# A change to a kernel

A Trainium2 kernel in raw Bass. Each change is traced through the code before it is run; then its result is given, and at the end why.

## The inputs

From the reference program:

~~~python
D_MODEL = 1024
BATCH = 1
SEQ = 256
DEPTH = 2
N_META = 16
N_HEADS = 16
N_KV_HEADS = 4
HEAD_DIM = 64
GQA_GROUP = N_HEADS // N_KV_HEADS
WINDOW = 128
BLOCK = 128
FRONT_PAD = (-N_META) % BLOCK
POOL_WINDOWS = (2, 4, 8, 16)
N_POOL_GROUPS = len(POOL_WINDOWS)
POOL_GROUP_DIM = D_MODEL // 8
POOL_DIM = N_POOL_GROUPS * POOL_GROUP_DIM
Q_DIM = N_HEADS * HEAD_DIM
KV_DIM = N_KV_HEADS * HEAD_DIM
IN_COLS = POOL_DIM + Q_DIM + 2 * KV_DIM + 2 * D_MODEL
SPLITS = [POOL_DIM, POOL_DIM + Q_DIM, POOL_DIM + Q_DIM + KV_DIM,
          POOL_DIM + Q_DIM + 2 * KV_DIM, POOL_DIM + Q_DIM + 2 * KV_DIM + D_MODEL]
D_FF = ((8 * D_MODEL // 3 + 127) // 128) * 128
RMS_EPS = 1e-6
NEG_INF = -1e30
FFN1_PRE, FFN1_POST, MIX_PRE, MIX_POST, FFN2_PRE, FFN2_POST = range(6)
kernel_name = "hybrid_pool_swa_gated_macaron"
_drawn_inputs = setup_inputs
def setup_inputs(seed: int = 0) -> dict:
    key = jax.random.key(seed)
    ks = jax.random.split(key, 13)
    nrm = lambda k, shape, fan_in: jax.random.normal(k, shape, jnp.float32) * (fan_in ** -0.5)
    x = jax.random.normal(ks[0], (BATCH, SEQ, D_MODEL), jnp.float32)
    meta_tokens = jax.random.normal(ks[1], (N_META, D_MODEL), jnp.float32)
    norm_g = 1.0 + 0.05 * jax.random.normal(ks[2], (DEPTH, 6, D_MODEL), jnp.float32)
    ffn_w_in = nrm(ks[3], (DEPTH, 2, D_MODEL, 2 * D_FF), D_MODEL)
    ffn_w_out = nrm(ks[4], (DEPTH, 2, D_FF, D_MODEL), D_FF)
    w_in = nrm(ks[5], (DEPTH, D_MODEL, IN_COLS), D_MODEL)
    pool_w_grp = nrm(ks[6], (DEPTH, N_POOL_GROUPS, POOL_GROUP_DIM, POOL_GROUP_DIM), POOL_GROUP_DIM)
    pool_scale = 1.0 + 0.05 * jax.random.normal(ks[7], (DEPTH, POOL_DIM), jnp.float32)
    w_pool_proj = nrm(ks[8], (DEPTH, POOL_DIM, D_MODEL), POOL_DIM)
    sinks = 0.5 * jax.random.normal(ks[9], (DEPTH, N_HEADS), jnp.float32)
    w_attn_proj = nrm(ks[10], (DEPTH, Q_DIM, D_MODEL), Q_DIM)
    w_o = nrm(ks[11], (DEPTH, D_MODEL, D_MODEL), D_MODEL)
    return {"x": x, "meta_tokens": meta_tokens, "norm_g": norm_g,
            "ffn_w_in": ffn_w_in, "ffn_w_out": ffn_w_out, "w_in": w_in,
            "pool_w_grp": pool_w_grp, "pool_scale": pool_scale,
            "w_pool_proj": w_pool_proj, "sinks": sinks,
            "w_attn_proj": w_attn_proj, "w_o": w_o}
def setup_inputs(seed=0):
    import zlib
    import numpy as np
    out = dict(_drawn_inputs(seed))
    spreads = {}
    factors = {'sinks': 5.523}
    for name, (base, spread) in spreads.items():
        noise = np.random.default_rng([zlib.crc32(name.encode()), seed]).standard_normal(out[name].shape)
        drawn = base * np.exp(spread * noise) if base else spread * noise
        out[name] = __import__('jax').numpy.asarray(drawn.astype(out[name].dtype))
    for name, factor in factors.items():
        out[name] = (out[name] * factor).astype(out[name].dtype)
    return out
~~~

## The kernel

This version passes the check below. Parts that the changes do not touch are left out, as marked.

~~~python
from contextlib import ExitStack
import numpy as np
import concourse.bass as bass
from concourse import mybir
F32 = mybir.dt.float32
F32R = mybir.dt.float32r
ALU = mybir.AluOpType
ACT = mybir.ActivationFunctionType
AX_X = mybir.AxisListType.X
ds = bass.ds
P = 128
D = 1024
SEQ = 256
META = 16
T = META + SEQ
DEPTH = 2
HEADS, KV_HEADS, DH = 16, 4, 64
# ... lines 18 to 21 left out
Q_DIM = HEADS * DH
KV_DIM = KV_HEADS * DH
# ... lines 24 to 26 left out
KD = D // P
# ... lines 28 to 32 left out
B1, B2 = slice(META, META + P), slice(META + P, T)
# ... lines 34 to 67 left out
OPEN_K = (slice(0, 1), slice(1, 2), slice(2, 4), slice(4, 6), slice(6, 8))
# ... lines 69 to 71 left out
FOURTH = (slice(0, KD // 2), slice(KD // 2, KD))
# ... lines 73 to 82 left out
def slopes():
    return [2.0 ** (-8.0 * (h + 1) / HEADS) for h in range(HEADS)]
def head_at(i):
    tile, side = divmod(i, 2)
    group, t = divmod(tile, 4)
    return 8 * group + 4 * side + t
def kv_at(i):
    tile, side = divmod(i, 2)
    return 2 * (tile // 4) + side
def open_order(piece):
    return (0, 2, 1) if OPEN_K[piece].stop == OPEN_K[piece].start + 1 else (0, 1, 2)
def unit_k(u):
    for first in U_FFN_OUT:
        if first <= u < first + N_OUT:
            return OUT_K[(u - first) % 4]
# ... lines 98 to 103 left out
def landed_at(u, layer, more=0):
    upto = sum(unit_dmas(v) for v in range(u % RING, u + 1, RING))
    return (layer * SLOT_DMAS[u % RING] + upto + more) * 16
def trunk(nc, x_columns, norm_columns, norm_g, ffn_w_in, ffn_w_out, w_in, pool_w_grp, w_pool_proj,
          sinks, w_attn_proj, w_o, geometry, out):
    with ExitStack() as ctx:
        def sb(name, shape, dt=F32):
            return ctx.enter_context(nc.sbuf_tensor(name, shape, dt))
        def sem(name):
            return ctx.enter_context(nc.semaphore(name))
# ... lines 114 to 127 left out
        half = sb("half", [P, 4])
# ... lines 129 to 135 left out
        sums = sb("sums", [P, 4])
        ssq = sb("ssq", [P, 2])
        ident = sb("ident", [P, P])
        ones = sb("ones", [P, 1])
        zeros = sb("zeros", [P, 1], F32R)
        g_all = sb("g_all", [P, DEPTH * NORMS * KD + DEPTH * GROUPS])
        g_cur = sb("g_cur", [P, NORMS * KD])
        half_g = sb("half_g", [P, KD])
        g_next = sb("g_next", [P, KD])
        g_out = sb("g_out", [P, 3 * KD])
        scale_cur = sb("scale_cur", [P, GROUPS])
        sink_all = sb("sink_all", [P, DEPTH * HEADS])
        sink_cur = sb("sink_cur", [P, HEADS])
        minus_sink = sb("minus_sink", [P, HEADS])
        geo = sb("geo", [P, BAND + META + GROUPS * PAD + KD])
        minus_distance = geo[:, 0:BAND]
        q_scale = geo[:, BAND + META + GROUPS * PAD:]
        causal0 = geo[0:META, BAND:BAND + META]
        ramp = geo[:, BAND + META:BAND + META + GROUPS * PAD].rearrange("p (g t) -> p g t", g=GROUPS)
        def end_of(item, at):
            name, shape, dt, start = item
            return at + -(-int(np.prod(shape[1:])) * 4 // 32) * 32
        def start_of(item, at):
            return at if item[3] is None else at + (item[3] - at) % LINE
        def extent(items, at):
            for item in items:
                at = end_of(item, start_of(item, at))
            return at
        ffn_items = [("hid_hi", [P, KF, ROW], F32R, START), ("hid_lo", [P, KF, ROW], F32R, START),
# ... lines 165 to 177 stand in the diff
        def place(items):
            at, placed = base, {}
            for item in items:
                name, shape, dt, start = item
                at = start_of(item, at)
                placed[name] = (nc.alloc_sbuf_tensor_at(name, shape, dt, offset=at), at)
                at = end_of(item, at)
            return placed
        ffn_placed, mix_placed = place(ffn_items), place(mix_items)
        hid_hi_rows, hid_lo_rows = (ffn_placed[name][0] for name in ("hid_hi", "hid_lo"))
        gate_r, silu, up_r, hid_f = (ffn_placed[name][0] for name in ("gate_r", "silu", "up_r", "hid_f"))
        kT, v_tok, v_meta, v_pair, gates, pool_u = (mix_placed[name][0] for name in (
            "kT", "v_tok", "v_meta", "v_pair", "gates", "pool_u"))
        z_hi, z_lo, o_hi = (mix_placed[name][0][:, :, 0:T] for name in ("z_hi", "z_lo", "o_hi"))
        o_lo = mix_placed["o_lo"][0][:, :, O_SHIFT:O_SHIFT + T]
        s_buf, pT, pT_meta, stats = (mix_placed[name][0] for name in ("s", "pT", "pT_meta", "stats"))
        s0_at = mix_placed["o_hi"][1] + 2 * O_ROW * 4
        s0 = nc.alloc_sbuf_tensor_at("s0", [32, HEADS, 32], F32, offset=s0_at)
        stats0 = nc.alloc_sbuf_tensor_at("stats0", [META, 4, HEADS], F32, offset=s0_at + HEADS * 32 * 4)
        w_grp = nc.alloc_sbuf_tensor_at("w_grp", [P, GROUPS, P], F32, offset=mix_placed["o_lo"][1] + 5 * O_ROW * 4)
        h0_scaled = r
        win = tmp
        vT_pair = tmp[:, :, 0:P]
        p_meta = acc
        p0T = sq[0:32].rearrange("p a t -> p (a t)")[:, 0:HEADS * 32].rearrange("p (h k) -> p h k", h=HEADS)
# ... lines 203 to 208 left out
        bank = [ctx.enter_context(nc.psum_tensor(f"bank{b}", [P, 512], F32)) for b in range(8)]
        score_bank = (bank[2], bank[3])
        pT_bank, pTm_bank, o_bank, small = bank[4], bank[5], bank[6], bank[7]
        warm, first_warm = o_bank, bank[2]
# ... lines 213 to 254 left out
        early_scaled = sem("early_scaled")
        early_sum = sem("early_sum")
        first_spread = sem("first_spread")
        t_first = sem("t_first")
        xhi_first = sem("xhi_first")
        silu_done = sem("silu_done")
        hf_ready = sem("hf_ready")
        hid_hi_ready = sem("hid_hi_ready")
        hid_ready = sem("hid_ready")
        v_spread = sem("v_spread")
        v_turned = sem("v_turned")
        v_ready = sem("v_ready")
        s0_done = sem("s0_done")
        s0_step = sem("s0_step")
        s0_exp = sem("s0_exp")
        score_done = sem("score_done")
        biased = sem("biased")
        sinks_set = sem("sinks_set")
        exp_done = sem("exp_done")
        den_ready = sem("den_ready")
        inv_ready = sem("inv_ready")
        p_ready = sem("p_ready")
        pT_done = sem("pT_done")
        pT_ready = sem("pT_ready")
        pT_cut = sem("pT_cut")
        banded = sem("banded")
        o_done = sem("o_done")
        o_meta_done = sem("o_meta_done")
        o_meta_ready = sem("o_meta_ready")
        ohi_ready = sem("ohi_ready")
        olo_ready = sem("olo_ready")
        tanh_done = sem("tanh_done")
        win_step = sem("win_step")
        win_done = sem("win_done")
        mixed_ready = sem("mixed_ready")
        grp_done = sem("grp_done")
        zhi_ready = sem("zhi_ready")
        zlo_ready = sem("zlo_ready")
        merged = sem("merged")
        h_turned = sem("h_turned")
        h_tok_ready = sem("h_tok_ready")
        y_tok_done = sem("y_tok_done")
        sums_done = sem("sums_done")
        ssq_ready = sem("ssq_ready")
        root_tok = sem("root_tok")
        end_step = sem("end_step")
        yg_ready = sem("yg_ready")
        out_ready = sem("out_ready")
        def split_parts(u, pieces=1, l=0):
            s, n = u % RING, unit_k(u) * UW
            if token_major(l, 1) and u >= U_FFN_OUT[1]:
                n = END_K[(u - U_FFN_OUT[1]) % 6] * HALF_D
            if not U_Q <= u < U_POOL:
                cuts = [n // pieces * i for i in range(pieces + 1)]
                return [(raw[:, s, a:b], w_hi[:, s, a:b], w_lo[:, s, a:b]) for a, b in zip(cuts, cuts[1:])]
            from_raw = raw[:, s, :].rearrange("p (k s t c) -> p t k s c", s=2, t=2, c=DH)
            to_hi, to_lo = (w[:, s, :].rearrange("p (k t s c) -> p t k s c", s=2, t=2, c=DH) for w in (w_hi, w_lo))
# ... lines 312 to 314 left out
        def open_parts(u, k):
            c = slice(k.start * UW, k.stop * UW)
# ... lines 317 to 321 left out
        def x_of(l, stage):
            return [rows[:, :, at:at + T] for rows, at in zip((x_hi_rows, x_lo_rows), X_SHIFT[l][stage])]
        def hid_of(l, f):
            return [rows[:, :, at:at + T] for rows, at in zip((hid_hi_rows, hid_lo_rows), HID_SHIFT[l][f])]
# ... lines 326 to 328 left out
        def _(sp):
# ... lines 330 to 333 left out
            def open_weights(piece):
                k = OPEN_K[piece]
                if k.stop == k.start + 1:
                    kk = slice(k.start * UW, k.stop * UW)
# ... lines 338 to 348 left out
            for half, k in enumerate(FOURTH):
                sp.dma_start(raw[:, 3, :].rearrange("p (k c) -> p k c", c=UW)[:, k, :], first_w[:, k, FF + UW:FF + 2 * UW]
                             ).then_inc((fourth_raw, raw_landed[3])[half], 16)
# ... lines 352 to 357 left out
            def ffn_loads(l, f):
# ... lines 359 to 361 left out
                if l + f == 0:
# ... lines 363 to 365 left out
                    sp.dma_start(sink_all[:, :], sinks.rearrange("(o l) h -> o (l h)", o=1).to_broadcast([P, DEPTH * HEADS])
# ... lines 367 to 391 left out
            for l in range(DEPTH):
# ... lines 393 to 395 left out
                v0, g0 = k0 + KV_DIM, k0 + 2 * KV_DIM
                for u in range(U_K, U_PP):
# ... lines 398 to 402 left out
                    if U_Q <= u < U_POOL:
                        c = q0 + (8 * ((u - U_Q) // 2) + 2 * ((u - U_Q) % 2)) * DH
                        to = raw[:, u % RING, :].rearrange("p (k s c) -> p k s c", s=2, c=P)
                        for side in range(2):
                            load(u, w[:, :, c + side * 4 * DH:c + side * 4 * DH + P], to[:, :, side, :])
# ... lines 408 to 416 left out
                for m in range(4):
# ... lines 418 to 420 left out
                    for g in range(2):
                        for side in range(2):
                            load(u, wa[g, side, :, :, m * UW:(m + 1) * UW], to[side * DH:(side + 1) * DH, g])
# ... lines 424 to 428 left out
            for b in range(2):
                for n in range(2):
                    c = slice(n * HALF_D, (n + 1) * HALF_D)
# ... lines 432 to 435 left out
        def _(pe):
# ... lines 437 to 461 left out
            def deep_three(u, l, q, x_at, starts, banks):
# ... lines 463 to 466 left out
                def high(c, k, first, end):
                    w = weights(u + c // 2, k, c % 2)
                    cols = slice(max(starts[c // 2], first), end)
                    pe.matmul(bank[banks[c]][:, cols], w[0], x_hi[:, k, cols], start=k == 0 and c >= CUT_TILES, stop=False)
                    pe.matmul(bank[banks[c]][:, cols], w[1], x_hi[:, k, cols], start=False, stop=False)
# ... lines 472 to 553 left out
            def unit(u, l, t, banks, lag, nk, a_hi, a_lo, more=0, more_t=0, t0=0, between=None, fresh=False):
                unit_split(u, l, more)
                for mt in range(2):
                    if mt == 1 and between is not None:
                        between()
                    if mt == 1 or not fresh:
                        tile_free(t + mt, l, lag, more_t)
                    unit_tile(u, l, mt, banks[mt], nk, a_hi, a_lo, t0)
            def sum_part(q, l, part):
# ... lines 563 to 570 left out
                for b, (first, size) in enumerate(blocks(q, l)):
                    if 0 < part == SUM_PARTS[q] - 1 and b == 1:
                        pe.wait_ge(sq_done, (n + 1) * KD)
                    last = pe.matmul(small[:, S_SUM + b:S_SUM + b + 1], src[:, first:first + size], ones[:, 0:1],
                                     start=(part == 0 and b == 0), stop=(part == SUM_PARTS[q] - 1),
                                     skip_group_check=True)
# ... lines 577 to 589 left out
            def spread_rms(q, l):
                pe.wait_ge(rt_ready, l * NORMS + q + 1)
                if q % 2 == 1:
                    first, n = blocks(q, l)[0]
                    pe.transpose(bank[SPREAD_BANK][:, 0:n], rt[0:n, 0:1].to_broadcast([n, P]),
                                 ident[0:n, 0:n]).then_inc(first_spread, 1)
                for b, (first, n) in enumerate(blocks(q, l)):
                    last = pe.transpose(small[:, S_BC + first:S_BC + first + n], rt[0:n, b:b + 1].to_broadcast([n, P]),
                                        ident[0:n, 0:n])
# ... lines 599 to 603 left out
            def ffn(f, l, t0=0):
# ... lines 605 to 613 left out
                for j, (banks, lag) in enumerate(in_turn):
# ... lines 615 to 618 left out
                    unit(u0 + 2 + j, l, tile0 + 4 + 2 * j, banks, lag, KD, x_hi, x_lo, t0=t0, fresh=j == 1 and l + f > 0)
# ... lines 620 to 625 left out
                for u in range(N_OUT):
                    pair, j = u // 4 % 2, u % 4
                    unit_split(u0 + u, l)
                    pe.wait_ge(hid_ready, l * 2 * KF + f * KF + OUT_K0[j] + OUT_K[j])
                    for mt in range(2):
                        if j == 0:
                            tile_free(tile0 + u // 4 * 2 + mt, l, 4)
                        for k in range(OUT_K[j]):
                            kk = OUT_K0[j] + k
                            last = products(bank[2 * pair + mt], weights(u0 + u, k, mt), hid_hi[:, kk, :],
# ... lines 636 to 645 left out
            def turn_h(i):
# ... lines 647 to 651 left out
                for j in range(4):
                    last = pe.transpose(bank[6 + i % 2][:, j * P:(j + 1) * P], h[:, 4 * half_d + j, (B1, B2)[b]], ident[:, :])
                last.then_inc(h_turned, 1)
            def end_out(l):
                hid_hi, hid_lo = hid_of(l, 1)
                u0 = U_FFN_OUT[1]
                for n in range(2):
                    banks = END_BANKS[n]
                    for g, (k0, nk) in enumerate(zip(END_K0, END_K)):
# ... lines 661 to 668 left out
                        def tile(k, b):
                            cols = slice(META + b * P, META + (b + 1) * P)
                            w = [t[:, s, (k - k0) * HALF_D:(k - k0 + 1) * HALF_D] for t in (w_hi, w_lo)]
                            ps = bank[banks[b]]
                            pe.matmul(ps[:, :], hid_hi[:, k, cols], w[0], start=k == 0, stop=False)
                            pe.matmul(ps[:, :], hid_hi[:, k, cols], w[1], start=False, stop=False)
                            return pe.matmul(ps[:, :], hid_lo[:, k, cols], w[0], start=False, stop=k == KF - 1)
                        if last_unit:
                            for b in range(2):
                                for k in range(k0, k0 + nk):
                                    last = tile(k, b)
                                last.then_inc((y_tok_done, unit_done)[b], 1)
                        else:
                            for k in range(k0, k0 + nk):
                                for b in range(2):
                                    last = tile(k, b)
                            last.then_inc(unit_done, 1)
                        if n == 0 and g < 4:
                            turn_h(g)
            def turn_v(l):
                for j in range(2):
                    for b, blk in enumerate((B1, B2)):
                        pe.transpose(pT_bank[:, b * KV_DIM + j * P:b * KV_DIM + (j + 1) * P], vT[:, j, blk], ident[:, :])
                if meta_queries(l):
                    for j in range(2):
# ... lines 694 to 701 stand in the diff
            def scores0(l):
                for i in range(HEADS):
                    last = pe.matmul((o_bank, small)[i % 2][0:META, i // 2 * META:(i // 2 + 1) * META], qT[rows(i), i // 2, 0:META],
                                     kT[rows(i), i // 8, 0:META], start=True, stop=True)
                last.then_inc(s0_done, 1)
            def scores(c, l):
                if c >= 1:
                    pe.wait_ge(biased, l * HEADS + 2 * c)
                for i in (2 * c, 2 * c + 1):
                    pe.matmul(score_bank[i % 2][:, 0:T], qT[rows(i), c, B2], kT[rows(i), i // 8, 0:T], start=True,
                              stop=True)
                for i in (2 * c, 2 * c + 1):
                    pe.matmul(score_bank[i % 2][:, T:BAND], qT[rows(i), c, B1], kT[rows(i), i // 8, 0:META + P],
                              start=True, stop=True).then_inc(score_done, 1)
            def turn_p(i, l):
                pe.wait_ge(p_ready, l * HEADS + i + 1)
                if i >= 1:
                    pe.wait_ge(pT_ready, l * HEADS + i)
                s = s_buf[:, i % 3, :]
                pe.transpose(pT_bank[:, 0:P], s[:, T + META:BAND], ident[:, :])
# ... lines 722 to 728 stand in the diff
                pe.wait_ge(v_ready, 2 * l + 2)
                pe.wait_ge(zlo_ready, (l + 1) * GROUPS)
                for i in range(HEADS):
                    c = slice(kv_at(i) * DH, (kv_at(i) + 1) * DH)
# ... lines 733 to 754 stand in the diff
                    pe.wait_ge(w_grp_in, l * 16 + 16)
                    pe.wait_ge(r_ready, l * 3 + 2)
                else:
                    pe.wait_ge(zlo_ready, l * GROUPS + g)
                pe.matmul(small[:, S_BC:S_BC + T], w_grp[:, g, :], pool_u[:, g, PAD:], start=True, stop=True
                          ).then_inc(grp_done, 1)
            def after_kv(l, t0):
                x_hi, x_lo = x_of(l, 1)
                for n in range(1, 4):
                    unit(U_Q + n, l, T_Q + 2 * n, Q_BANKS[n], (8, 6, 4, 4)[n], KD, x_hi, x_lo, t0=t0, fresh=n == 1)
                    if n == 2:
                        turn_v(l)
                unit(U_POOL, l, T_POOL, (2, 3), 2, KD, x_hi, x_lo)
                if meta_queries(l):
                    scores0(l)
                unit(U_POOL + 1, l, T_POOL + 2, (0, 1), 4, KD, x_hi, x_lo)
                def gate_tile(m):
                    if m % 2 == 0:
                        unit_split(U_GATE + m // 2, l)
                    tile_free(T_GATE + m, l, 2)
                    unit_tile(U_GATE + m // 2, l, m % 2, m % 2, KD, x_hi, x_lo, t0)
# ... lines 776 to 783 stand in the diff
                        group(c - 1, l)
                    if c == META_STEP and meta_queries(l):
                        attend_meta(l)
                    gate_tile(2 * c + 1)
                    if c >= 1:
                        turn_p(2 * c - 1, l)
                def pool_unit(m):
                    unit(U_PP + m, l, T_PP + 2 * m, (2 * (m % 2), 2 * (m % 2) + 1), 2 if m == 0 else 4,
                         GROUPS, z_hi, z_lo, t0=t0)
                pe.wait_ge(zlo_ready, (l + 1) * GROUPS)
                pe.wait_ge(biased, (l + 1) * HEADS)
                pool_unit(0)
                attend(KD - 2, l)
                turn_p(HEADS - 2, l)
                pool_unit(1)
                turn_p(HEADS - 1, l)
                pool_unit(2)
                attend(KD - 1, l)
                pool_unit(3)
                if meta_queries(l):
                    pe.wait_ge(o_meta_ready, l + 1)
                pe.wait_ge(olo_ready, (l + 1) * KD)
                for m in range(4):
                    b = 2 * (m % 2)
# ... lines 808 to 835 left out
        def _(act):
# ... lines 837 to 891 left out
            def silus(f, l, pair, more=0):
                for j in range(2):
                    act.wait_ge(tile_read, l * TILES + T_FFN_IN[f] + 4 * pair + j + 1 + TR0 + more * 4)
                    act.wait_ge(hf_ready, l * 2 * KF + f * KF + 2 * pair + j + 1 + more * 2)
# ... lines 896 to 965 left out
                    take_h(i)
                for i in range(7, 10):
                    split_hi(u0 + i, l)
                square_tok(0, 0)
                square_tok(0, 1)
                split_hi(u0 + 10, l)
                split_hi(u0 + 11, l)
                square_tok(1, 0)
                end_root(0)
                square_tok(1, 1)
                end_root(1)
            def exps(i, l):
                act.wait_ge(biased, l * HEADS + i + 1)
                s, st = s_buf[:, i % 3, :], stats[:, i % 3, :]
                both = s[:, 0:META + P]
                act.activation(both, both, ACT.Exp, scale=-1.0, bias=st[:, 2:3], accum_out=st[:, 4:5])
                act.activation(s[:, T:BAND], s[:, T:BAND], ACT.Exp, scale=-1.0, bias=st[:, 3:4], accum_out=st[:, 5:6])
                act.activation(st[:, 6:8], st[:, 2:4], ACT.Exp, bias=sink_cur[:, i:i + 1]).then_inc(exp_done, 1)
            def take_pT(i, l):
                act.wait_ge(pT_done, l * HEADS + i + 1)
                if i >= 2:
                    act.wait_ge(o_done, l * KD + i // 2)
                last = act.activation(pT[:, i % 2, 0:2 * P], pT_bank[:, 0:2 * P], ACT.Copy)
                if i % 2 == 1:
# ... lines 990 to 996 stand in the diff
                act.wait_ge(tile_read, l * TILES + T_GATE + m + 1 + TR0)
                act.activation(gates[:, m, :], gates[:, m, :], ACT.Tanh, scale=0.5).then_inc(tanh_done, 1)
            def merge_hi(m, l):
                x_hi, _ = x_of(l, 2)
                act.wait_ge(merged, l * KD + m + 1)
                act.activation(x_hi[:, m, :], gates[:, m, :], ACT.Copy, scale=0.5).then_inc(xhi_ready, 1)
            act.dma_start(g_all[:, :], norm_columns).then_inc(norms_in, 16)
            act.preload_act_table(ACT.Silu)
            def first_operand(k):
                x_hi, _ = x_of(0, 0)
                act.activation(x_hi[:, k, :], h[:, k, :], ACT.Copy, scale=g_all[:, k:k + 1]).then_inc(xhi_ready, 1)
            def first_square(k):
                if k >= 3:
                    act.wait_ge(acc_done, k - 2)
                to = acc[:, :] if k == 0 else sq[:, k % 2, :]
                act.activation(to, h[:, k, :], ACT.Square).then_inc(sq_done, 1)
            def open_split(u, piece):
                last = piece == LAST_PIECE
                if last:
                    act.wait_ge(raw_landed[u], landed_at(u, 0))
                else:
                    act.wait_ge(first_raw[piece][u % len(first_raw[piece])], 16)
                w, hi, _ = open_parts(u, OPEN_K[piece])
                act.activation(hi, w, ACT.Copy).then_inc(hi_done if last else first_hi, 1)
            def fourth_split(half):
                if half == 0:
                    act.wait_ge(fourth_raw, 16)
                else:
                    act.wait_ge(raw_landed[3], landed_at(3, 0))
                w, hi, _ = open_parts(3, FOURTH[half])
                act.activation(hi, w, ACT.Copy).then_inc((fourth_hi, hi_done)[half], 1)
            act.wait_ge(norms_in, 16)
            for piece, ks in enumerate(OPEN_K):
                act.wait_ge(columns_in[piece], 16)
                for k in range(ks.start, ks.stop):
                    first_operand(k)
                for u in open_order(piece):
                    open_split(u, piece)
                for k in range(ks.start, ks.stop):
                    first_square(k)
            fourth_split(0)
            fourth_split(1)
            for l in range(DEPTH):
                ffn(0, l)
                act.wait_ge(layer_consts, l + 1)
                pre_norm(l * NORMS + 2, g_cur[:, 2 * KD:3 * KD], l * 3 * KD + KD, U_Q + 1, l)
                act.preload_act_table(ACT.Exp)
                for u in range(42, 46):
                    split_hi(u, l)
# ... lines 1046 to 1052 stand in the diff
                last.then_inc(v_ready, 1)
                for u in range(46, 49):
                    split_hi(u, l)
                if meta_queries(l):
                    act.wait_ge(s0_step, l * S0_STEPS + S0_SHIFTED)
                    act.activation(s0[0:META, :, 0:META], s0[0:META, :, 0:META], ACT.Exp)
                    act.activation(stats0[:, 2, :], stats0[:, 1, :], ACT.Exp).then_inc(s0_exp, 1)
                for c in range(KD):
                    split_hi(49 + c, l)
                    if c >= 1:
                        tanh(2 * c - 2, l)
                        tanh(2 * c - 1, l)
                        take_pT(2 * c - 2, l)
                    exps(2 * c, l)
                    exps(2 * c + 1, l)
                    if c >= 1:
                        take_pT(2 * c - 1, l)
                split_hi(57, l)
                tanh(2 * KD - 2, l)
                tanh(2 * KD - 1, l)
                take_pT(HEADS - 2, l)
                split_hi(58, l)
                take_pT(HEADS - 1, l)
                split_hi(59, l)
# ... lines 1077 to 1108 left out
        def _(dve):
# ... lines 1110 to 1130 left out
            def layer_columns(l):
# ... lines 1132 to 1137 left out
                for g in range(2):
                    dve.tensor_copy(sink_cur[:, 8 * g:8 * g + 8].rearrange("p (t s) -> p s t", s=2),
                                           sink_all[:, ds(l * HEADS + 8 * g, 8)].rearrange("p (s t) -> p s t", s=2)
# ... lines 1141 to 1205 left out
            def boundary(n, l, at, columns):
                spread = small[:, S_BC:S_BC + T]
                x_hi, _ = x_of(*divmod(at // KD, 4))
                def normed(k, first=0, end=T):
                    dve.scalar_tensor_tensor(out=tmp[:, k % 2, first:end], in0=y[:, k, first:end],
                                             scalar=g_cur[:, (2 * n + 1) * KD + k:(2 * n + 1) * KD + k + 1],
                                             in1=spread[:, first:end], op0=ALU.mult, op1=ALU.mult
# ... lines 1213 to 1218 left out
                def first_operand(first, end, ready):
                    dve.scalar_tensor_tensor(out=x_hi[:, 0, first:end], in0=tmp[:, 0, first:end], scalar=gain0[:, 0:1],
                                             in1=h0_scaled[:, first:end], op0=ALU.mult, op1=ALU.add).then_inc(ready, 1)
# ... lines 1222 to 1225 left out
                first, size = blocks(2 * n + 1, l)[0]
                cut = first + size
                assert cut == first_columns(l * NORMS + 2 * n + 1)
                dve.wait_ge(first_spread, l * 3 + n + 1)
                dve.scalar_tensor_tensor(out=tmp[:, 0, first:cut], in0=y[:, 0, first:cut],
# ... lines 1231 to 1237 left out
                first_operand(first, cut, xhi_first)
# ... lines 1239 to 1315 left out
                n = 2 * f
                early_lows(n, l, 0, (g_cur[:, 2 * KD:3 * KD], g_next)[f])
                early_lows(n, l, 1, g_out[:, n * KD:(n + 1) * KD])
                if f == 0:
                    split_lo(U_K, l)
                    split_lo(U_V, l)
                    take_out(3, between=lambda: split_and_root(U_Q, l, 1))
                    boundary(0, l, l * 4 * KD + KD, g_cur[:, 2 * KD:3 * KD])
                else:
                    split_lo(0, l + 1)
                    split_lo(1, l + 1)
                    take_out(3, between=lambda: split_and_root(2, l + 1, 5))
                    boundary(2, l, l * 4 * KD + 4 * KD, g_next)
            def take(u, fin, l, banks, how, last_square=None, between=None):
                for j in range(2):
                    if j == 1 and between is not None:
                        between()
                    tile_done(u, fin, l, j)
                    if j == 1 and last_square is not None:
                        dve.wait_ge(sq_done, last_square)
                    how(j, bank[banks[j]][:, 0:T]).then_inc(tile_read, 1)
            def spread_v(l):
                dve.wait_ge(tile_read, l * TILES + T_KV + 4 + TR0)
                dve.wait_ge(consts, l + 2)
# ... lines 1340 to 1346 stand in the diff
                def how(j, ps):
                    c = 2 * n + j
                    if meta_queries(l):
                        dve.scalar_tensor_tensor(out=qT[:, c, 0:META], in0=ps[:, 0:META], scalar=DH ** -0.5,
                                                 in1=r[:, 0:META], op0=ALU.mult, op1=ALU.mult)
                    return dve.scalar_tensor_tensor(out=qT[:, c, META:T], in0=ps[:, META:T], scalar=q_scale[:, c:c + 1],
                                                    in1=r[:, META:T], op0=ALU.mult, op1=ALU.mult)
                take(U_Q + n, F_Q + n, l, Q_BANKS[n], how)
            def take_pool(n, l, between=None):
                take(U_POOL + n, F_POOL + n, l, (2 - 2 * n, 3 - 2 * n), lambda j, ps: dve.tensor_tensor(
                    pool_u[:, 2 * n + j, PAD:], ps, r[:, :], ALU.mult), between=between)
            def take_gate_tile(m, l):
                tile_done(U_GATE + m // 2, F_GATE + m // 2, l, m % 2)
                dve.tensor_tensor(gates[:, m, :], bank[m % 2][:, 0:T], r[:, :], ALU.mult).then_inc(tile_read, 1)
            def step0(n, l, ins):
                ins.then_inc(s0_step, 1)
                dve.wait_ge(s0_step, l * S0_STEPS + n)
            p0 = s0[0:META, :, 0:META]
            def softmax0_shift(l):
                dve.wait_ge(s0_done, l + 1)
                dve.wait_ge(consts, l + 2)
                for side in range(2):
                    ps = (o_bank, small)[side][0:META, 0:HEADS // 2 * META].rearrange("p (c k) -> p c k", k=META)
                    last = dve.tensor_tensor(s0[0:META, side::2, 0:META], ps,
                                             causal0.unsqueeze(1).to_broadcast([META, HEADS // 2, META]), ALU.add)
# ... lines 1372 to 1375 left out
                step0(5, l, dve.tensor_tensor(p0, p0, stats0[:, 0, :].unsqueeze(2).to_broadcast([META, HEADS, META]),
# ... lines 1377 to 1381 left out
            def softmax0_scale(l):
                step0(8, l, dve.reciprocal(stats0[:, 3, :], stats0[:, 3, :]))
                step0(9, l, dve.tensor_tensor(p0, p0, stats0[:, 3, :].unsqueeze(2).to_broadcast([META, HEADS, META]),
# ... lines 1385 to 1387 left out
            def bias_and_max(i, l):
                s, st = s_buf[:, i % 3, :], stats[:, i % 3, :]
                n = l * HEADS + i + 1
# ... lines 1391 to 1393 left out
                for b, keys in enumerate((slice(0, T), slice(T, BAND))):
                    last = dve.tensor_tensor_reduce(out=s[:, keys], in0=score_bank[i % 2][:, keys], in1=minus_distance[:, keys],
# ... lines 1396 to 1401 left out
            def invert_sum(i, l):
                st = stats[:, i % 3, :]
                n = l * HEADS + i + 1
# ... lines 1405 to 1408 left out
            def take_o(c, l):
                dve.wait_ge(o_done, l * KD + c + 1)
                dve.tensor_copy(o_hi[:, c, META:T], o_bank[:, META:T]).then_inc(ohi_ready, 1)
                dve.wait_ge(ohi_ready, l * (KD + 1) + c + 1 + (meta_queries(l) and c > META_STEP - 2))
                dve.tensor_tensor(o_lo[:, c, META:T], o_bank[:, META:T], o_hi[:, c, META:T].bitcast(F32), ALU.subtract
                                  ).then_inc(olo_ready, 1)
# ... lines 1415 to 1461 left out
            def fourth_split(half):
                if half == 0:
# ... lines 1464 to 1466 left out
                w, hi, lo = open_parts(3, FOURTH[half])
                dve.tensor_tensor(lo, w, hi.bitcast(F32), ALU.subtract).then_inc((fourth_lo, lo_done)[half], 1)
# ... lines 1469 to 1561 left out
            def times_g(n, b):
                dve.wait_ge(sums_done, 2 * n + b + 1)
                c = slice(n * HALF_D, (n + 1) * HALF_D)
# ... lines 1565 to 1569 left out
            def end_rms(b, between):
                c = slice(b, b + 1)
# ... lines 1572 to 1583 left out
            def final_sum(n, b):
                c = slice(n * HALF_D, (n + 1) * HALF_D)
# ... lines 1586 to 1609 left out
        def _(pool):
            pool.sem_inc(hf_ready, 2)
            pool.memset(ident[:, :], 0.0).then_inc(win_step, 1)
            pool.memset(zeros[:, :].bitcast(F32), 0.0)
            pool.memset(half[:, :], -0.5)
# ... lines 1615 to 1618 left out
            pool.affine_select(out=ident[:, :], in_=ident[:, :], compare_op=ALU.not_equal, fill=1.0, base=0,
# ... lines 1620 to 1629 left out
            def inverse_rms(q, l):
                pool.wait_ge(var_ready, l * 3 + q // 2 + 1)
                pool.tensor_tensor(rt[:, 0:3], var[:, 0:3], half[:, 0:3], ALU.pow).then_inc(rt_ready, 1)
# ... lines 1633 to 1643 left out
                        pool.wait_ge(hid_hi_ready, n + 1)
                        pool.wait_ge(hf_ready, n + 3)
                        pool.tensor_tensor(hid_lo[:, ds(i * 2 + j, 1), :].rearrange("p o t -> p (o t)"), hid_f[:, j, :],
                                           hid_hi[:, ds(i * 2 + j, 1), :].rearrange("p o t -> p (o t)").bitcast(F32),
                                           ALU.subtract).then_inc(hid_ready, 1)
                if not token_major(l, f):
                    add_squares(4 * f + 1, l)
            def window(g, l):
                done = sum(n + 2 for n in range(g))
                src, at = pool_u[:, g, :], 0
                for d in range(g + 1):
                    lag = 1 << d
                    dst = win[:, (2 * g - d) % 2, :]
                    a = at + lag
                    pool.tensor_tensor(dst[:, a:], src[:, a:], src[:, a - lag:PAD + T - lag], ALU.add
                                       ).then_inc(win_step, 1)
                    src, at = dst, a
                    pool.wait_ge(win_step, l * WIN_STEPS + done + d + 2)
                pool.tensor_tensor(src[:, PAD:2 * PAD], src[:, PAD:2 * PAD], ramp[:, g, :], ALU.mult
                                   ).then_inc(win_step, 1)
                pool.wait_ge(win_step, l * WIN_STEPS + done + g + 3)
                pool.sem_inc(win_done, 1)
            def normalise(i, l):
                s, st = s_buf[:, i % 3, :], stats[:, i % 3, :]
# ... lines 1668 to 1674 stand in the diff
            def cut_triangles(i, l):
                pool.wait_ge(pT_ready, l * HEADS + i + 1)
                before, own = pT[:, i % 2, P:2 * P], pT[:, i % 2, 2 * P:3 * P]
                pool.affine_select(out=own, in_=before, compare_op=ALU.is_ge, fill=0.0, base=0, pattern=[[1, P]],
                                   channel_multiplier=-1)
                pool.affine_select(out=before, in_=before, compare_op=ALU.is_ge, fill=0.0, base=-1, pattern=[[-1, P]],
                                   channel_multiplier=1).then_inc(pT_cut, 1)
            for l in range(DEPTH):
                ffn(0, l)
                inverse_rms(2, l)
                pool.memset(pool_u[:, :, 0:PAD], 0.0)
                pool.memset(vT_pair, 0.0)
                pool.memset(pT_meta[:, :, :], 0.0)
                pool.memset(s0[:, :, :], 0.0).then_inc(consts, 1)
                pool.wait_ge(consts, l + 2)
                for c in range(KD):
                    if c < GROUPS:
                        pool.wait_ge(tile_read, l * TILES + T_POOL + c + 1 + TR0)
                        if c >= 1:
                            pool.wait_ge(mixed_ready, l * GROUPS + c)
                        window(c, l)
                    if c >= 1:
                        cut_triangles(2 * c - 2, l)
                    normalise(2 * c, l)
# ... lines 1699 to 1701 left out
                cut_triangles(HEADS - 2, l)
                cut_triangles(HEADS - 1, l)
# ... lines 1704 to 1722 left out
def geometry_table():
    keys = np.arange(T)
    parts = []
    for first, n_keys in ((META + P, T), (META, META + P)):
        d = (first + np.arange(P))[:, None] - keys[None, :n_keys]
        parts.append(np.where(keys[None, :n_keys] < META, 0.0, np.where((d >= 0) & (d < WINDOW), -d, -FAR)))
# ... lines 1729 to 1733 left out
    parts.append(np.array([[DH ** -0.5 / slopes()[head_at(2 * c + p // DH)] for c in range(KD)] for p in range(P)]))
# ... lines 1735 to 1737 left out
def laid_out(inputs, name):
# ... lines 1739 to 1743 left out
    if name == "norm_columns":
        rows = [np.asarray(inputs[n]).reshape(-1, P) for n in ("norm_g", "pool_scale")]
        return np.ascontiguousarray(np.concatenate(rows).T)
    return np.ascontiguousarray(inputs[name])
def kernel(**inputs):
# ... lines 1749 to 1752 left out
    for name in _INS:
        a = laid_out(inputs, name)
        arrays[f"in_{name}"] = a
        args.append(nc.dram_tensor(f"in_{name}", a.shape, F32, kind="ExternalInput").ap())
# ... lines 1757 to 1760 left out
~~~

## The check

Each version is built for the chip and then run in the instruction-level simulator with its race detector on. The run must end, and the outputs must be finite and agree with the reference within bounds. A version can fail by a data race, a semaphore race, a deadlock, NaN or inf, wrong values, a read of memory that it has not written, or a refusal by the build. The simulator fills memory that was never written with NaN and refuses most reads of bytes that still belong to an earlier tile.

## Change 1, to the kernel above

~~~diff
--- before.py
+++ after.py
@@ -165,13 +165,13 @@
                      ("gate_r", [P, 2, T], F32, None), ("silu", [P, 2, T], F32, None), ("up_r", [P, 2, T], F32, None),
                      ("hid_f", [P, 2, T], F32, None)]
         mix_items = [("kT", [P, 2, T], F32, None), ("v_tok", [P, 2, KV_DIM], F32, None), ("v_meta", [META, KV_DIM], F32, None),
-                     ("v_pair", [4 * META, 2, P], F32, None),
+                     ("v_pair", [P, 2, P], F32, None),
                      ("gates", [P, 2 * KD, T], F32, None), ("pool_u", [P, GROUPS, PAD + T], F32, None),
                      ("z_hi", [P, GROUPS, Z_ROW], F32R, None),
                      ("z_lo", [P, GROUPS, Z_ROW], F32R, None), ("o_hi", [P, KD, O_ROW], F32R, 0),
                      ("o_lo", [P, KD, O_ROW], F32R, 0),
                      ("s", [P, 3, BAND], F32, None), ("pT", [P, 2, 3 * P], F32, None),
-                     ("pT_meta", [4 * META, 2, 2 * P], F32, None), ("stats", [P, 3, 8], F32, None)]
+                     ("pT_meta", [P, 2, 2 * P], F32, None), ("stats", [P, 3, 8], F32, None)]
         base = nc.sbuf_base
         arena_bytes = max(extent(ffn_items, base), extent(mix_items, base)) - base
         sb("arena", [P, arena_bytes // 4])
@@ -694,8 +694,7 @@
                         pe.transpose(pTm_bank[0:META, j * P:(j + 1) * P], vT[:, j, 0:META], ident[:, :])
                 pe.wait_ge(v_spread, l + 1)
                 for j in range(2):
-                    last = pe.transpose(pTm_bank[0:4 * META, KV_DIM + j * P:KV_DIM + (j + 1) * P], vT_pair[:, j, 0:4 * META],
-                                        ident[:, :])
+                    last = pe.transpose(pTm_bank[:, KV_DIM + j * P:KV_DIM + (j + 1) * P], vT_pair[:, j, :], ident[:, :])
                 last.then_inc(v_turned, 1)
             def rows(i):
                 return slice((i % 2) * DH, (i % 2) * DH + DH)
@@ -722,7 +721,7 @@
                 last = pe.transpose(pT_bank[:, P:2 * P], s[:, META:META + P], ident[:, :])
                 if i % 2 == 1:
                     c = i // 2 % 2 * P
-                    last = pe.transpose(pTm_bank[0:4 * META, 0:P], p_meta[:, c:c + 4 * META], ident[:, :])
+                    last = pe.transpose(pTm_bank[:, 0:P], p_meta[:, c:c + P], ident[:, :])
                 last.then_inc(pT_done, 1)
             def attend_meta(l):
                 pe.wait_ge(s0_step, (l + 1) * S0_STEPS)
@@ -733,22 +732,39 @@
                     last = pe.matmul(small[rows(i), i // 2 * META:(i // 2 + 1) * META], v_meta[0:META, c],
                                      p0T[0:META, i, 0:META], start=True, stop=True)
                 last.then_inc(o_meta_done, 1)
-            def attend(n, l):
+            def attend_values(n, l, fresh, done):
                 pair = (2 * n, 2 * n + 1)
                 pe.wait_ge(pT_cut, l * HEADS + pair[1] + 1)
+                if fresh:
+                    pe.wait_ge(olo_ready, l * KD + n)
+                v_cols = [slice(kv_at(i) * DH, (kv_at(i) + 1) * DH) for i in pair]
+                for i in pair:
+                    pe.matmul(o_bank[rows(i), META:T], v_tok[:, 0, v_cols[i % 2]], pT[:, i % 2, 0:2 * P], start=fresh,
+                              stop=False, skip_group_check=True)
+                for i in pair:
+                    last = pe.matmul(o_bank[rows(i), META + P:T], v_tok[:, 1, v_cols[i % 2]], pT[:, i % 2, 2 * P:3 * P],
+                                     start=False, stop=done, skip_group_check=True)
+                if done:
+                    last.then_inc(o_done, 1)
+            def attend_meta_keys(n, b, first):
+                half, cols = slice(DH * b, DH * (b + 1)), slice(P * b, P * (b + 1))
+                pe.matmul(o_bank[:, META + P * b:META + P * (b + 1)], v_pair[half, n // 4, :], pT_meta[half, n % 2, cols],
+                          start=first, stop=False, skip_group_check=True)
+            def attend(n, l):
+                attend_values(n, l, True, False)
+                pe.matmul(o_bank[:, META:T], v_pair[:, n // 4, :], pT_meta[:, n % 2, :], start=False, stop=True,
+                          skip_group_check=True).then_inc(o_done, 1)
+            def score_and_attend(c, l):
+                n = c - 2
+                pe.wait_ge(pT_ready, l * HEADS + 2 * n + 2)
                 if n == 0:
                     pe.wait_ge(v_ready, 2 * l + 2)
                 else:
                     pe.wait_ge(olo_ready, l * KD + n)
-                v_cols = [slice(kv_at(i) * DH, (kv_at(i) + 1) * DH) for i in pair]
-                for i in pair:
-                    pe.matmul(o_bank[rows(i), META:T], v_tok[:, 0, v_cols[i % 2]], pT[:, i % 2, 0:2 * P], start=True,
-                              stop=False, skip_group_check=True)
-                for i in pair:
-                    pe.matmul(o_bank[rows(i), META + P:T], v_tok[:, 1, v_cols[i % 2]], pT[:, i % 2, 2 * P:3 * P],
-                              start=False, stop=False, skip_group_check=True)
-                pe.matmul(o_bank[:, META:T], v_pair[:, n // 4, :], pT_meta[:, n % 2, :], start=False, stop=True,
-                          skip_group_check=True).then_inc(o_done, 1)
+                attend_meta_keys(n, 1, True)
+                scores(c, l)
+                attend_meta_keys(n, 0, False)
+                attend_values(n, l, False, True)
             def group(g, l):
                 pe.wait_ge(mixed_ready, l * GROUPS + g + 1)
                 if g == 0:
@@ -776,8 +792,9 @@
                 for c in range(KD):
                     gate_tile(2 * c)
                     if c >= 2:
-                        attend(c - 2, l)
-                    scores(c, l)
+                        score_and_attend(c, l)
+                    else:
+                        scores(c, l)
                     if c >= 1:
                         turn_p(2 * c - 2, l)
                     if 1 <= c <= GROUPS:
@@ -990,7 +1007,7 @@
                     if i == 1:
                         act.wait_ge(consts, l + 2)
                     for b in range(2):
-                        rows, cols = slice(2 * META * b, 2 * META * (b + 1)), slice(P * b, P * (b + 1))
+                        rows, cols = slice(DH * b, DH * b + 2 * META), slice(P * b, P * (b + 1))
                         last = act.activation(pT_meta[rows, i // 2 % 2, cols], pTm_bank[rows, 0:P], ACT.Copy)
                 last.then_inc(pT_ready, 1)
             def tanh(m, l):
@@ -1046,7 +1063,7 @@
                 act.wait_ge(v_turned, l + 1)
                 act.activation(v_tok[:, :, :], pT_bank[:, :].rearrange("p (b c) -> p b c", b=2), ACT.Copy
                                ).then_inc(v_ready, 1)
-                last = act.activation(v_pair[:, :, :], pTm_bank[0:4 * META, KV_DIM:2 * KV_DIM].rearrange(
+                last = act.activation(v_pair[:, :, :], pTm_bank[:, KV_DIM:2 * KV_DIM].rearrange(
                     "p (j c) -> p j c", j=2), ACT.Copy)
                 if meta_queries(l):
                     last = act.activation(v_meta[:, :], pTm_bank[0:META, 0:KV_DIM], ACT.Copy)
@@ -1340,7 +1357,7 @@
                 for side in range(2):
                     rows = slice(side * DH, (side + 1) * DH)
                     for b in range(2):
-                        c = (2 * b + side) * META
+                        c = b * DH + side * META
                         last = dve.tensor_copy(vT_pair[rows, :, c:c + META], vT[rows, :, 0:META])
                 last.then_inc(v_spread, 1)
             def take_q(n, l):
@@ -1668,7 +1685,7 @@
                 pool.wait_ge(inv_ready, l * HEADS + i + 1)
                 for b, keys in ((1, s[:, 0:META + P]), (0, s[:, T:BAND])):
                     inv = st[:, 1 - b:2 - b]
-                    n, c = keys.shape[1] - META, i // 2 % 2 * P + (2 * b + i % 2) * META
+                    n, c = keys.shape[1] - META, i // 2 % 2 * P + b * DH + i % 2 * META
                     pool.tensor_tensor(p_meta[:, c:c + META], keys[:, 0:META], inv.to_broadcast([P, META]), ALU.mult)
                     last = pool.tensor_tensor(keys[:, META:], keys[:, META:], inv.to_broadcast([P, n]), ALU.mult)
                 last.then_inc(p_ready, 1)
~~~

### Trace

1. Hunks in order.
 - Allocation: `v_pair` and `pT_meta` grow from 64 to 128 partitions, free sizes unchanged.
 - `turn_v`: transposes all 128 columns of `vT_pair` into `pTm_bank` columns 256:512.
 - `turn_p`: transposes 128 columns of `p_meta` instead of 64.
 - PE attention: splits into `attend_values`, `attend_meta_keys` and `score_and_attend`, on `o_bank` (bank 6), with waits on `pT_cut`, `pT_ready`, `v_ready`, `olo_ready` and increment of `o_done`.
 - Gate loop: c>=2 uses `score_and_attend`, c<2 plain `scores`.
 - ACT: `take_pT` rows move to 0:32 and 64:96; `v_pair` copy covers all rows.
 - DVE `spread_v`: column `b * DH + side * META`.
 - Pool `normalise`: column `i // 2 % 2 * P + b * DH + i % 2 * META`.

2. Space and aliasing. `end_of` uses only `shape[1:]`, so `v_pair` stays 1024 bytes and `pT_meta` 2048 bytes per partition. No offset moves. Rows 64:128 lie in the same arena bytes that FFN buffers use at other times, and the same layer order separates them. Closed.

3. Layout of the meta values. `vT_pair = tmp[:, :, 0:P]` is zeroed whole by Pool. `c` takes 0, 64 for side 0 and 16, 80 for side 1; the last column is 95. After the transpose, rows 0:32 and 64:96 hold values and rows 32:64 and 96:128 hold zeros. ACT copies all 128 rows to `v_pair`, so every row is written before `v_ready` reaches 2l+2.

4. Layout of the meta probabilities. For i=0 the columns are 0 (b=0) and 64 (b=1); for i=1, 16 and 80; for i=2, 128 and 192; for i=15 (pair 7, slot 1), 144 and 208. The transpose reads c:c+128, either 0:128 or 128:256, inside T=272. Are columns 32:64 unwritten? `p_meta = acc`, and `first_square(0)` writes `acc[:, :]` in full, so they hold old finite sums. A transposed column lands only in its own output row, and ACT reads bank rows 0:32 and 64:96 only. The other slot's columns, written by Pool for the next pair, are disjoint from this read.

5. Zeros in `pT_meta`. `pool.memset(pT_meta[:, :, :], 0.0)` covers 128 rows. ACT waits `consts` at l+2 for i=1 and writes row half b at column half b only. Rows 32:64 and 96:128 and the off-diagonal blocks stay zero. PE's read is ordered through `pT_ready`. `attend` for n=6, 7 with K=128 therefore remains block diagonal.

6. Accumulation in bank 6, first trip c=2, n=0. The first matmul is b=1: rows 64:128, columns 144:272, start=True, output on 128 partitions. By the Trainium skill's PSUM page this clears the bits of the whole bank on all four quadrants and sets those of columns 144:272. Then b=0 writes 16:144 with start=False: bits clear, so it overwrites. `attend_values(fresh=False)` adds to 16:272 in both partition halves, then adds own-block keys to 144:272. The sum equals the former one. Nothing else starts a group in bank 6 meanwhile: `scores` uses banks 2 and 3. Value is right.

7. Reuse of bank 6. For n>=1 the wait is `olo_ready >= l*8+n`, which follows both DVE reads of `take_o(n-1)`. For n=0 there is no `olo_ready` wait. Could `softmax0_shift` still read `o_bank`? `pT_ready >= 16l+2` rests on `p_ready`, `inv_ready` and the DVE queue; formerly the n=0 gate was `pT_cut`, which comes after `pT_ready`. The DVE placement of the shift is in left-out lines, but the protection through `inv_ready` is the same. The meta matmuls need only ACT's copy, not the Pool triangles, so `pT_ready` suffices for them; `attend_values` still waits `pT_cut` before reading `pT`.

8. Deadlock, since `scores(c)` with its wait `biased >= 16l+2c` now precedes `attend_values`. Suppose DVE put `take_o(c-2)` ahead of the bias of item 2c-1. Could that work before and hang now? ACT performs `take_pT(2c-3)` in its iteration c-1 after `exps(2c-1)`, which waits `biased >= 16l+2c`. So `pT_ready >= 16l+2c-2`, on which the old `pT_cut` wait also rested, already implies `biased >= 16l+2c`. The new wait asks for nothing extra. Middle trip c=4: `pT_ready >= 6` needs `exps(7)`, hence `biased >= 8`. Last trip c=7: `pT_ready >= 12` needs `biased >= 14`. `pT_cut` for 2c-2 items does not depend on `scores(c)`. No cycle shows.

9. Counts. n=0..5 give one `o_done` each through `done=True`; n=6, 7 give one each in `attend`. Eight per layer, matching `l * KD + c + 1`. The increment sits on the last matmul, and PE matmuls complete in program order. ACT's reuse waits (`o_done >= l*8 + i//2`) keep `pT` and `pT_meta` slots safe.

10. Row tiles. b=1 runs at row group 64:128 and b=0 at 0:64, both into bank 6. The Trainium skill's PSUM page says two TensorE writes from different row tiles into one bank and quadrant at once collide. Between them stand four `scores` matmuls: even rows 0:64 with 272 and 144 columns into bank 2, odd rows 64:128 into bank 3. b=0 needs row group 0:64 and follows both even ones in program order, 416 columns of streaming, while b=1 streams 128. Matmuls end in order, so b=1 has left the bank by then. The value matmuls that follow b=0 use all rows, including those of b=0, and do not form a separate concurrent row tile. Whether a checker demands a semaphore here is not shown; by timing no overlap appears.

11. Operand legality. `v_pair[half, n//4, :]` and `pT_meta[half, n%2, cols]` share start partition 0 or 64 and K=64, with output [128, 128]. ACT rows start at 0 and 64. `scores(0)` and `scores(1)` remain issued once each. Fine.

12. Weighing. Layout, zeros, bits, counts and waits all agree. The riskiest new access is the b=0 meta matmul into bank 6 after the b=1 one from another row group; the `scores(c, l)` call between them separates the two. A collision report is the residual risk. The forecast is a pass.

Verdict before the run: it passes the check (chance of passing: 80 in 100).

### Result

The version failed with a data race.

~~~text
PsumBankConflict: PSUM bank conflict (core 0): PE WRITE(bank6) and the earlier PE WRITE(bank6) both use PSUM bank 6, partitions 0-31, and nothing orders them: the earlier instruction is PE instruction #2164 and engine PE is only synchronized with PE instructions through #2139. PSUM collision: two Tensor Engine matmuls from different row tiles (stationary operands at SBUF partitions 64 and 0, tiling mode 64x128) write the same PSUM bank quadrant (partitions 0-127 and 0-127) without ordering. The PE array runs different row tiles of one tiling mode concurrently; on trn2 this is NRT error 1004 (PSUM_COLLISION) at 4 or more fp32 columns per matmul and silently wrong sums at 1-2 columns.
Prior Instruction I-2354 :  PE Matmult wait:S[v_ready]>=2 out=[dt.float32@bank6_set+144:[[512, 128], [1, 128]]] in=[dt.float32@pT_meta_67_set+32896:[[512, 64], [1, 128]], dt.float32@v_pair_58_set+16384:[[256, 64], [1, 128]]] start_tensor_calc=True stop_tensor_calc=False tile_size=(64, 128) tile_position=(64, 0) 
Current Instruction I-2360 :  PE Matmult out=[dt.float32@bank6_set+16:[[512, 128], [1, 128]]] in=[dt.float32@pT_meta_67_set:[[512, 64], [1, 128]], dt.float32@v_pair_58_set:[[256, 64], [1, 128]]] start_tensor_calc=False stop_tensor_calc=False tile_size=(64, 128) tile_position=(0, 0) 
~~~

## Trying a fix

Step 10 named this pair but cleared it by streaming time. The message pairs I-2354, the `attend_meta_keys(n, 1, True)` matmul at tile position (64, 0), with I-2360, its `attend_meta_keys(n, 0, False)` partner at (0, 0). Both write bank 6 on partitions 0-127. Only the four `scores(c, l)` matmuls stand between them; queue order and disjoint columns do not order different row tiles. A repair can make PE wait for completion of the b=1 matmul before b=0. A semaphore on that matmul, awaited after `scores(c, l)`, supplies exactly that and keeps the split and its order; `score_done` would order it too, but would also wait for the scores. The value matmuls come after the same wait, and `attend` issues its meta matmul over all 128 rows, so no other printed place of the change needs it.

~~~diff
--- before.py
+++ after.py
@@ -279,4 +279,5 @@
         pT_cut = sem("pT_cut")
         banded = sem("banded")
+        meta_half_done = sem("meta_half_done")
         o_done = sem("o_done")
         o_meta_done = sem("o_meta_done")
@@ -749,6 +750,6 @@
             def attend_meta_keys(n, b, first):
                 half, cols = slice(DH * b, DH * (b + 1)), slice(P * b, P * (b + 1))
-                pe.matmul(o_bank[:, META + P * b:META + P * (b + 1)], v_pair[half, n // 4, :], pT_meta[half, n % 2, cols],
-                          start=first, stop=False, skip_group_check=True)
+                return pe.matmul(o_bank[:, META + P * b:META + P * (b + 1)], v_pair[half, n // 4, :],
+                                 pT_meta[half, n % 2, cols], start=first, stop=False, skip_group_check=True)
             def attend(n, l):
                 attend_values(n, l, True, False)
@@ -762,6 +763,7 @@
                 else:
                     pe.wait_ge(olo_ready, l * KD + n)
-                attend_meta_keys(n, 1, True)
+                attend_meta_keys(n, 1, True).then_inc(meta_half_done, 1)
                 scores(c, l)
+                pe.wait_ge(meta_half_done, l * (KD - 2) + n + 1)
                 attend_meta_keys(n, 0, False)
                 attend_values(n, l, False, True)
~~~

Each of the six trips per layer increments `meta_half_done` once, before its own wait, so `l * (KD - 2) + n + 1` is met exactly at 1 to 6 and then 7 to 12, and no deadlock arises. Completion of the b=1 write then precedes b=0 and the value matmuls. One more semaphore should fit. The residual risk is a second report on bank 6, from the change of tile shape before the value matmuls or from the earlier n=0 start. A pass is likely. Chance of passing: 85 in 100.

The patched version passed the check.

The run confirms that ordering b=0 behind b=1's completion clears the report and that no second fault shows; the patched version was not run on a chip. The patch cures the fault and keeps the split. One "Only" in the cause is too strong: `scores(c, l)` also holds `pe.wait_ge(biased, l * HEADS + 2 * c)`, which does not order the pair.

## Why change 1 failed

The deciding rule is in the message and on the Trainium skill's PSUM page: software must synchronize different row tiles of one tiling mode that write one bank and quadrant. Before the change `attend` had one meta matmul, on rows 0:64, and value matmuls over all 128 rows, so it had no second row group. The hazard class harms a chip (error at four or more columns; these have 128); whether this pair would overlap behind `scores` is not run.

The trace in hindsight. Step 10 found the exact pair and closed it wrongly. It said "b=1 has left the bank by then" and "by timing no overlap appears", with the checker's demand left as "not shown". It took program-order completion and 416 streamed columns for ordering, although the page that it cites puts the synchronization of row tiles on software. The printed code has no `wait_ge` on b=1's completion and the check runs with its race detector on, which was enough to forecast a data race. The timing argument has some ground, since matmuls do end in program order, but the message rejects that as ordering here.

Step 10's remark on the value matmuls fits their full-partition operands, and the patched version passed with no wait for b=0's completion between b=0 and them. Step 6's phrase "Nothing else starts a group in bank 6 meanwhile" settles accumulation bits, not collisions. Step 12 ranked this the riskiest access, yet it held that the `scores(c, l)` call "separates the two", which is false as ordering, and still forecast a pass.

To carry over. When two matmuls from different row tiles of one tiling mode, such as K=64 parts at partitions 0 and 64, write the same PSUM bank and share a quadrant, look for a wait before the second that implies the first has completed, or an explicit drain between them; intervening matmuls and disjoint columns do not count as ordering.
